# A change to a kernel

A Trainium2 kernel in raw Bass. Each change is traced through the code before it is run; then its result is given, and at the end why.

## The inputs

From the reference program:

~~~python
D_MODEL = 1024
BATCH = 1
SEQ = 256
DEPTH = 1
ATT_HEADS = 8
ATT_KV_HEADS = 2
ATT_HEAD_DIM = 64
ATT_GROUP = ATT_HEADS // ATT_KV_HEADS
WINDOW = 128
BLOCK = 128
ML_HEADS = 4
ML_HEAD_DIM = 128
ML_CHUNK = 64
CONV_WIDTH = 4
MEM_LEN = 256
X_HEADS = 4
X_HEAD_DIM = 128
N_GROUPS = 4
EXPERTS_PER_GROUP = 8
N_EXPERTS = N_GROUPS * EXPERTS_PER_GROUP
TOP_K = 2
D_EXPERT = 512
MOE_BLOCK = 128
EPS = 1e-6
ATT_Q = ATT_HEADS * ATT_HEAD_DIM
ATT_KV = ATT_KV_HEADS * ATT_HEAD_DIM
ML_W = ML_HEADS * ML_HEAD_DIM
MIX_WIDTH = ATT_Q + ML_W
IN_SPLITS = [ATT_Q, ATT_KV, ATT_KV, 2 * ML_W, ML_W, ML_W, 2 * ML_HEADS]
IN_COLS = sum(IN_SPLITS)
IN_OFFSETS = [int(v) for v in np.cumsum(IN_SPLITS)[:-1]]
DEPTH_2 = 2
N_MIXERS = 4
D_FF = 2816
REL_BUCKETS = 32
REL_MAX_DIST = 2048
REL_HEADS = 8
A_HEADS = 8
A_HEAD_DIM = D_MODEL // A_HEADS
IDX_HEADS = 8
IDX_DIM = 64
TOPK_MAX = 256
Q_BLOCK = 128
A_IN = 3 * D_MODEL + IDX_HEADS * IDX_DIM + IDX_DIM + IDX_HEADS
B_CHUNK = 128
B_GROUPS = 8
def setup_inputs(seed=0):
    out = dict(first_inputs(seed))
    for name, value in second_inputs(seed + 1).items():
        if name != "x":
            out[name + "_2"] = value
    return out
def setup_inputs(seed=0):
    import zlib
    import numpy as np
    out = dict(_drawn_inputs(seed))
    spreads = {}
    factors = {'norm_cross': 8.0,
     'norm_mem': 4.162,
     'b_router_group': 16.131,
     'b_router_expert': 4.452,
     'b_b_in_2': 4.06,
     'b_ln_g_2': 3.416,
     'b_ln_b_2': 8.0,
     'norm_ffn': 3.106,
     'b_b_sp_2': 3.334}
    for name, (base, spread) in spreads.items():
        noise = np.random.default_rng([zlib.crc32(name.encode()), seed]).standard_normal(out[name].shape)
        drawn = base * np.exp(spread * noise) if base else spread * noise
        out[name] = __import__('jax').numpy.asarray(drawn.astype(out[name].dtype))
    for name, factor in factors.items():
        out[name] = (out[name] * factor).astype(out[name].dtype)
    return out
~~~

## The kernel

This version passes the check below. Parts that the changes do not touch are left out, as marked.

~~~python
import itertools
import numpy as np
import concourse.bass as bass
from concourse import mybir
from contextlib import ExitStack
F32 = mybir.dt.float32
F32R = mybir.dt.float32r
I32 = mybir.dt.int32
ALU = mybir.AluOpType
ACT = mybir.ActivationFunctionType
AX = mybir.AxisListType
NEG = -1.0e30
# ... lines 13 to 17 left out
CONST_AT = {"ident": (0, 128), "upper": (128, 512), "eye": (640, 512), "causal": (1152, 512),
            "iota": (1664, 32), "ones": (1696, 128), "alibi": (1828, 2048), "places": (3876, 256),
# ... lines 20 to 29 left out
def shape_constants():
# ... lines 31 to 37 left out
    put("upper", np.stack([(p + 128 * j) <= s for j in range(2)], 1).astype(np.float32))
# ... lines 39 to 47 left out
    put("ones", np.ones((128, 128)))
# ... lines 49 to 65 left out
    def at(self, name):
        assert not self.known or name in self.known, name
        return self.sem, self.known.get(name, self.step)
# ... lines 69 to 72 left out
def weight_parts():
    parts, stage = [], {}
    def cols(name, at, c0, c1):
        for k in (0, 4):
            parts.append((4, c1 - c0, [(name, at, 128 * k, c0, c1)]))
    def pair(name, at, c0, u0, n):
        for k in (0, 4):
            parts.append((4, 2 * n, [(name, at, 128 * k, c0, c0 + n), (name, at, 128 * k, u0, u0 + n)]))
    def deep(name, at, r0, nk):
        for k in range(0, nk, 2):
            parts.append((2, 1024, [(name, at, r0 + 128 * k, 0, 1024)]))
    def ffn(name, i, j):
        stage[name] = len(parts)
# ... lines 86 to 89 left out
    def joined(name, at, spans):
        for k in (0, 4):
            parts.append((4, sum(c1 - c0 for c0, c1 in spans), [(name, at, 128 * k, c0, c1) for c0, c1 in spans]))
    stage["in"] = len(parts)
# ... lines 94 to 101 left out
    stage["out"] = len(parts)
    for k in (0, 4):
        for c in (0, 512):
            parts.append((4, 512, [("w_out", (0,), 128 * k, c, c + 512)]))
    stage["cq"] = len(parts)
    cols("w_cq", (0,), 0, 512)
    stage["co"] = len(parts)
    deep("w_co", (0,), 0, 4)
    stage["moe"] = len(parts)
    for e in range(32):
        g = len(parts)
        cols("w_e_gate", (0, e), 0, 512)
        u = len(parts)
        cols("w_e_up", (0, e), 0, 512)
        if 0 < e < 31:
            deep("w_e_down", (0, e - 1), 0, 4)
            parts.append(parts.pop(u + 1))
            stage["down", e - 1] = (u + 1, u + 2)
        stage["gate", e], stage["up", e] = (g, g + 1), (u, len(parts) - 1)
    for e in (30, 31):
        stage["down", e] = (len(parts), len(parts) + 1)
        deep("w_e_down", (0, e), 0, 4)
    ffn("f0", 0, 0)
    stage["a_in"] = len(parts)
    for c in (2048, 3072):
        cols("a_w_in_2", (0,), c, c + 512)
    parts.append((8, 72, [("a_w_in_2", (0,), 0, 3584, 3656)]))
    for c in (0, 512, 1024, 1536, 2560):
        cols("a_w_in_2", (0,), c, c + 512)
    stage["a_out"] = len(parts)
# ... lines 132 to 135 left out
    stage["b_in"] = len(parts)
# ... lines 137 to 140 left out
    stage["b_out"] = len(parts)
# ... lines 142 to 144 left out
    stage["end"] = len(parts)
    return parts, stage
# ... lines 147 to 152 left out
def split_plan(n, spans):
    buffer, left, after, extra = {}, {}, {}, {}
# ... lines 155 to 157 left out
    for j in range(n):
        for x, (start, _) in enumerate(spans):
            if j == start:
                extra[j] = nxt
                buffer[nxt], left[nxt] = SPLIT + x, None
                nxt += 1
        after[j] = None
# ... lines 165 to 168 left out
    return buffer, left, after, extra
STAGES = ("first", "memory", "cross", "moe", "f0", "A", "f1", "f2", "B", "f3", "end")
LANDINGS = ("ident", "cst", "rows", "x0", "x1", "rel", "ones", "mem", "b", "toep", "sel", "gmix", "gmem", "ga", "gl", "gc", "late", "gf", "gn", "gcn", "wr", "xn", "zero", "yy", "bt", "ki",
            "wsp", "bsp", "bcol", "bv", "gain", "out", "w0", "half0", "half1", "park0", "park1", "park2", "park3", "park4", "park5", "w1", "w2", "w3", "w4", "xg0", "xg1", "yd0", "yd1",
            "rest_xg", "rest_w", "rest_yd")
A0 = 32296
class Kernel:
    def __init__(self, nc, ctx, a, out, counts):
        self.nc, self.a, self.out = nc, a, out
        self.base = -(-nc.sbuf_base // 32) * 32
        self.signals, self.counts = {}, counts
        def make(name, step=1):
            self.signals[name] = Signal(ctx.enter_context(nc.semaphore("s_" + name)), counts.get(name, {}), step)
            return self.signals[name]
        self.first, self.memory, self.cross, self.moe, self.f0, self.A, self.f1, self.f2, self.B, self.f3, self.end = [
            Stage(make, n) for n in STAGES]
        self.rest = Stage(make, "rest")
        self.w_hi, self.w_lo, self.w_used = make("w_hi"), make("w_lo"), make("w_used")
        self.d = {n: make("d_" + n, 16) for n in LANDINGS}
        self.parts, self.at = weight_parts()
        first = self.at["moe"]
        self.parked = {first + SPLIT: "park0", first + SPLIT + 1: "park1", first + 7: "park2", first + 8: "park3",
                       first + 12: "park4", first + 13: "park5"}
        self.line = [i for i in range(len(self.parts)) if i not in self.parked]
# ... lines 193 to 199 stand in the diff
        self.rows = at("rows", 1960, 128)
        self.X = at("X", 2088, 2, 1024)
        self.xtmp = at("xtmp", 4136, 2, 512)
        self.small = at("small", 5160, 512)
        self.ring = at("ring", 5672, RING, PART)
        self.XT = (at("XTh", 15912, 8, 256, dtype=F32R), at("XTl", 17960, 8, 256, dtype=F32R))
        self.wh = at("wh", 20008, SPLIT, PART, dtype=F32R)
        self.wl = at("wl", 26152, SPLIT, PART, dtype=F32R)
        self.PS = ctx.enter_context(nc.psum_tensor("PS", [128, 4096], F32))
        self.xn_d = nc.dram_tensor("xn_d", (256, 1024), F32, kind="Internal").ap()
        self.y_d = nc.dram_tensor("y_d", (512, 1024), F32, kind="Internal").ap()
        self.toep = nc.dram_tensor("toep", (8, 128, 512), F32, kind="Internal").ap()
        self.ident, self.iota, self.ones = [self.const(n) for n in ("ident", "iota", "ones")]
        late = self.cst[:, CONST_AT["eye"][0]:CONST_AT["eye"][0] + LATE_W]
        self.late, self.places, self.before, self.slot = late, late[:, 0:256], late[:, 256:288], late[:, 288:296]
        self.ranks, self.odd = late[:, 296:424], late[:, 424:456]
        self.upper = self.const("upper").rearrange("p (j s) -> p j s", j=2)
        self.eye = self.const("eye").rearrange("p (j s) -> p j s", j=2)
        self.causal = self.const("causal").rearrange("p (t s) -> p t s", t=2)
        self.tiny_at = 0
        tiny = self.tiny
        self.sink, self.bgate, self.brout = tiny(8), tiny(8), tiny(36)
        self.rtab, self.mhalf, self.ss, self.rstd = tiny(8), tiny(8), tiny(2), tiny(2)
# ... lines 223 to 230 left out
        here = self.here
        self.MT = (here("MTh", 0, 8, 256, dtype=F32R), here("MTl", 2048, 8, 256, dtype=F32R))
# ... lines 233 to 253 left out
        self.warm = here("warm", 20512, 128)
        self.xsc, self.gcross = here("xsc", 8224, 2, 1024), here("gcross", 10272, 1024)
        self.qrow, self.qcT = here("qrow", 11296, 2, 512), here("qcT", 15392, 4, 256)
        self.Lc, self.pcT = here("Lc", 16416, 2, 4, 256), here("pcT", 18464, 2, 8, 128)
        self.W0 = here("W0", 0, 4096)
        self.xsm = here("xsm", 0, 2, 1024)
        self.PT, self.hotg = here("PT", 1024, 256), here("hotg", 1536, 2, 2, 128)
        self.xg = (here("xg0", 5800, 1024), here("xg1", 2048, 1024))
        self.yy = (here("yy0", 5800, 1024), here("yy1", 2048, 1024), here("yy2", 0, 1024), here("yy3", 3072, 1024))
        self.gffn = here("gffn", 3072, 1024)
        self.gfin = here("gfin", 4096, 1024)
        self.wr = here("wr", 6176, 8, 36)
        self.rt = here("rt", 5408, 2, 36)
        self.both = here("both", 5480, 2, 32, dtype=F32R)
        self.upper_r = at("upper_r", 4136, 2, 256, dtype=F32R)
        self.wk = here("wk", 5544, 4, 2, 32)
        self.Z = here("Z", 5120, 4, 32)
        self.gm = here("gm", 5312, 2, 2)
        self.yr = here("yr", 6824, 2, 1024)
        self.Rk = here("Rk", 6824, 4, 128, dtype=F32R)
        self.H = here("H", 8104, 2, 128)
        self.gs, self.us = here("gs", 8872, 512), here("us", 9384, 512)
# ... lines 276 to 287 stand in the diff
        self.hTm = [[here(f"hTm{x}{h}", 14768 + 1024 * x + 512 * h, 4, 128, dtype=F32R) for h in T] for x in T]
        self.more = (here("moreh", 16816, PART, dtype=F32R), here("morel", 18864, PART, dtype=F32R))
        self.parks = {"park0": here("park0", 14768, PART), "park1": here("park1", 12720, PART),
                      "park2": at("park2", 15912, PART), "park3": at("park3", 17960, PART),
                      "park4": here("park4", 6824, PART), "park5": here("park5", 0, PART)}
        self.hs = here("hs", 0, 4, 256)
        self.hr = here("hr", 1024, 4, 256)
        self.hT = (here("hTh", 2048, 22, 256, dtype=F32R), here("hTl", 7680, 22, 256, dtype=F32R))
        self.xg_ = here("xg_", 18864, 2, 1024)
        self.gain = self.xtmp.rearrange("p a b -> p (a b)")
        self.qA, self.kA = here("qA", 0, 8, 256), here("kA", 2048, 8, 256)
        self.pa = (here("pa0", 0, 1024), here("pa1", 1024, 2048))
        self.vA = here("vA", 4096, 2, 1024)
        self.qi, self.ki, self.ki2 = here("qi", 6144, 4, 256), here("ki", 7168, 256), here("ki2", 7424, 256)
        self.BT = (here("BT0", 7680, 8, 128), here("BT1", 8704, 8, 256))
        self.sc = (here("sc0", 10752, 128), here("sc1", 10880, 256))
        self.w0, self.w1 = here("w0", 11136, 256), here("w1", 11392, 256)
        self.La = (here("La0", 11648, 8, 128), here("La1", 12672, 8, 256))
        self.rb, self.diag = here("rb", 14720, 256), here("diag", 19744, 2, 128)
        self.ident_r = here("ident_r", 14976, 128, dtype=F32R)
        self.mk = (here("mk0", 15104, 128, dtype=F32R), here("mk1", 15232, 256, dtype=F32R))
        self.more_a = (here("more_ah", 6144, PART, dtype=F32R), here("more_al", 8192, PART, dtype=F32R))
        self.uT, self.vv = here("uT", 0, 24, 256), here("vv", 6144, 6, 2, 512)
        self.yT = (here("yTh", 6144, 24, 256, dtype=F32R), here("yTl", 0, 24, 256, dtype=F32R))
# ... lines 312 to 317 left out
    def place(self, name, o, *dims, dtype=F32):
        n = int(np.prod(dims))
        assert self.base + 4 * (o + n) <= self.nc.sbuf_usable_end, name
        return self.nc.alloc_sbuf_tensor_at(name, [128, *dims], dtype, offset=self.base + 4 * o).ap()
    def here(self, name, o, *dims, dtype=F32):
        return self.place(name, A0 + o, *dims, dtype=dtype)
# ... lines 324 to 330 left out
    def bank(self, b, n=512, o=0):
        return self.PS[:, b * 512 + o:b * 512 + o + n]
# ... lines 333 to 335 left out
    def raw(self, i):
        if i in self.parked:
            return self.parks[self.parked[i]]
        return self.ring[:, self.line.index(i) % RING, 0:self.parts[i][0] * self.parts[i][1]]
    def landing(self, i):
        return self.d[self.parked[i] if i in self.parked else f"w{self.line.index(i) % RING}"]
    def part_in(self, i):
        return self.a["wt"][self.part_at[i]:self.part_at[i + 1]].rearrange("(p n) -> p n", p=128)
    def pieces(self, i):
        n, b = self.parts[i][0] * self.parts[i][1], self.buffer[i]
        both = (self.wh[:, b, :], self.wl[:, b, :]) if b < SPLIT else (self.more, self.more_a)[b - SPLIT]
        return [x[:, 0:n] for x in both]
    def weights(self, i):
        return [x.rearrange("p (k n) -> p k n", n=self.parts[i][1]) for x in self.pieces(i)]
def wide(x, n, m):
    return x.unsqueeze(2).broadcast_to([128, n, m])
def load_part(sp, k, i):
    if i >= len(k.parts):
        return
    if k.parked.get(i) in ("park0", "park1"):
        sp.wait_ge(*k.cross.pe.at("pt1"))
    elif k.parked.get(i) in ("park2", "park3"):
        sp.wait_ge(*k.moe.pe.at("lg"))
    elif i in k.parked:
        sp.wait_ge(*k.moe.pe.at("xt0.1g"))
        sp.wait_ge(*k.d["xn"].at("xn"))
    elif i >= RING:
        sp.wait_ge(*k.w_lo.at(k.line[k.line.index(i) - RING]))
    sp.dma_start(k.raw(i), k.part_in(i)).then_inc(*k.landing(i).up(i))
def split_hi(s, k, i):
    if i is None:
        return
    if k.left[i] is not None:
        s.wait_ge(*k.w_used.at(k.left[i]))
    s.wait_ge(*k.landing(i).at(i))
    s.activation(k.pieces(i)[0], k.raw(i), ACT.Copy).then_inc(*k.w_hi.up(i))
def split_lo(v, k, i):
    if i is None:
        return
    v.wait_ge(*k.w_hi.at(i))
    h, l = k.pieces(i)
    v.tensor_tensor(l, k.raw(i), h.bitcast(F32), ALU.subtract).then_inc(*k.w_lo.up(i))
HALVES = (slice(0, 1024), slice(1024, 2048))
def split_half_hi(s, k, i, x):
    s.wait_ge(*(k.landing(i).at(i) if x else k.d[f"half{i}"].at(i)))
    s.activation(k.pieces(i)[0][:, HALVES[x]], k.raw(i)[:, HALVES[x]], ACT.Copy).then_inc(
        *k.w_hi.up(i if x else f"half{i}"))
def split_half_lo(v, k, i, x):
    h, l = [y[:, HALVES[x]] for y in k.pieces(i)]
# ... lines 385 to 409 left out
        mm = pe.transpose(k.bank(entry_bank(h, t, nn), 128, 128 * j), src[:, t, o:o + 128], k.ident)
# ... lines 411 to 430 left out
def plain_half(pe, k, t, nn):
# ... lines 432 to 434 left out
        mm = pe.transpose(k.bank(2 * t + nn, 128, 128 * j), k.X[:, t, o:o + 128], k.ident)
    mm.then_inc(*k.moe.pe.up(f"xt{t}.{nn}"))
def plain_copy(s, k, t, nn):
    s.wait_ge(*k.moe.pe.at(f"xt{t}.{nn}"))
    s.activation(k.xcol[:, 4 * nn:4 * nn + 4, 128 * t:128 * t + 128],
                 k.bank(2 * t + nn).rearrange("p (k i) -> p k i", k=4), ACT.Copy).then_inc(*k.moe.s.up(f"xc{t}.{nn}"))
def moe_squares(s, k, t):
    s.wait_ge(*k.cross.v.at(f"xx{t}.1"))
    s.activation(k.sqm, k.X[:, t, :], ACT.Square, accum_out=k.ss[:, t:t + 1]).then_inc(*k.moe.s.up(f"sq{t}"))
# ... lines 444 to 461 left out
def enter_gpsimd(g, k, m, rstd=None):
    rstd = k.rstd if rstd is None else rstd
    for t in T:
        g.wait_ge(*m.v.at(f"ms{t}"))
        g.tensor_tensor(rstd[:, t:t + 1], rstd[:, t:t + 1], k.mhalf[:, 0:1], ALU.pow).then_inc(*m.g.up(f"rs{t}"))
# ... lines 467 to 565 left out
def warm(pe, k, left, right, b, n):
    for _ in range(n):
        pe.matmul(k.bank(b, 128), lhsT=left, rhs=right, start=True, stop=True)
def first_tensor(pe, k):
    m, PS, bank, XT, MT, M = k.first, k.PS, k.bank, k.XT, k.MT, k.memory
    pe.wait_ge(*m.v.at("warm"))
    warm(pe, k, k.warm, k.warm, 7, 10)
    pe.wait_ge(*k.d["ident"].at("ident"))
    enter_tensor(pe, k, m, 0, 0, k.xs1)
    warm(pe, k, k.warm, k.warm, 7, 4)
# ... lines 576 to 599 left out
    pe.wait_ge(*k.d["ones"].at("ones"))
    pe.wait_ge(*m.v.at("diag1"))
    for t in T:
        mm = pe.matmul(bank(3, 128, 128 * t), lhsT=k.ones, rhs=k.diag[:, t, :], start=True, stop=True)
# ... lines 604 to 618 left out
        mm = pe.transpose(bank(3, 8, 256 + 8 * t), k.gT[0:8, 128 * t:128 * t + 128], k.ident[0:8, 0:8])
# ... lines 620 to 652 left out
    for t in T:
        mm = pe.matmul(bank(7, 128, 128 * t), lhsT=k.ones, rhs=k.diagm[:, t, :], start=True, stop=True)
# ... lines 655 to 672 left out
    for j in T:
        pe.matmul(PS[0:4, 3584:3840], lhsT=gi3[:, j, 0:4], rhs=k.eye[:, j, :], start=j == 0, stop=False)
        mm = pe.matmul(PS[0:4, 3584:3840], lhsT=nlf[:, j, :], rhs=k.upper[:, j, :], start=False, stop=j == 1)
# ... lines 676 to 683 left out
        mm = pe.matmul(PS[:, 2048 + 256 * h:2304 + 256 * h], lhsT=k.sel[:, 128 * h:128 * h + 128], rhs=k.crow,
                       start=True, stop=True)
    for t in T:
        for j in range(t + 1):
            mm = pe.matmul(bank(7, 4, 4 * t), lhsT=k.upper[:, j, 128 * t:128 * t + 128], rhs=lf3[:, j, :], start=j == 0,
# ... lines 689 to 698 left out
        mm = pe.matmul(PS[:, 256 * h:256 * h + 256], lhsT=k.cv[:, h, 128:256], rhs=k.cv[:, 4 + h, :], start=True,
                       stop=True)
# ... lines 701 to 818 left out
    i = k.at["co"]
# ... lines 820 to 840 left out
def first_vector(v, k):
    m, PS, bank, XT, M, c = k.first, k.PS, k.bank, k.XT, k.memory, k.cross
    i = k.at["in"]
    v.memset(k.warm, 0.0).then_inc(*m.v.up("warm"))
    v.memset(k.mhalf, -0.5)
# ... lines 846 to 1079 left out
        v.wait_ge(*c.s.at(f"oh{t}"))
        v.tensor_tensor(l, bank(t).rearrange("p (h s) -> p h s", h=4), h.bitcast(F32), ALU.subtract).then_inc(
            *c.v.up(f"ol{t}"))
    def turned_q(t):
        v.wait_ge(*c.pe.at(f"qt{t}"))
        v.tensor_copy(k.qcT[:, :, 128 * t:128 * t + 128], bank(4 + t).rearrange("p (h s) -> p h s", h=4)).then_inc(
            *c.v.up(f"qt{t}"))
    turned_q(0)
    split_lo(v, k, k.after[i])
    largest(0, 0)
    largest(0, 1)
    turned_q(1)
    for h in range(4):
        share(0, h)
    largest(1, 0)
    for x in T:
        v.wait_ge(*c.pe.at(("ph0", "pt0")[x]))
        v.tensor_copy(k.pcT[:, 0, 4 * x:4 * x + 4].rearrange("p a b -> p (a b)"), bank(2 + x)).then_inc(
            *c.v.up(f"pT0.{x}"))
    largest(1, 1)
    for h in range(4):
# ... lines 1101 to 1106 stand in the diff
    i = k.at["co"]
    for t in T:
        for nn in T:
            v.wait_ge(*(k.w_used.at(i + 1) if t and nn else c.pe.at(f"d{t}.{nn}")))
# ... lines 1111 to 1116 stand in the diff
    s.dma_start(k.gmix, a["norm_mix"].broadcast_to([128, 1024])).then_inc(*k.d["gmix"].up("gmix"))
    s.dma_start(k.rows[0:8, :], a["conv_b"][0].rearrange("(k p) -> k p", p=128)).then_inc(*k.d["rows"].up("convb"))
    s.dma_start(k.rows[8:40, :], a["conv_w"][0].rearrange("w (k p) -> (w k) p", p=128)).then_inc(
        *k.d["rows"].up("convw"))
    i = k.at["in"]
    enter_high(s, k, m, 0, 0, None, (0,))
    for x in T:
        split_half_hi(s, k, 0, x)
    enter_high(s, k, m, 0, 0, None, (1,))
    for x in T:
        split_half_hi(s, k, 1, x)
    enter_high(s, k, m, 1, 0)
    for t in T:
        s.activation(k.xs1[:, t, :], k.X[:, t, :], ACT.Square, accum_out=k.ss[:, t:t + 1]).then_inc(*m.s.up(f"sq{t}"))
    split_hi(s, k, 2)
    split_hi(s, k, k.after[i])
    s.wait_ge(*m.pe.at("frow"))
    s.activation(k.frow, PS[0:8, 3072:3584], ACT.Copy).then_inc(*m.s.up("frow"))
    split_hi(s, k, k.after[i + 1])
    for t in T:
        s.wait_ge(*m.g.at(f"rs{t}"))
# ... lines 1138 to 1187 left out
    s.activation(k.cv, k.cv, ACT.Silu).then_inc(*m.s.up("cv"))
# ... lines 1189 to 1232 left out
        s.activation(k.qrow[:, t, :], bank(t), ACT.Copy).then_inc(*c.s.up(f"q{t}"))
    row(0)
    split_hi(s, k, k.after[i])
    s.wait_ge(*k.d["toep"].at("toep"))
    s.activation(k.upper_r, k.upper, ACT.Copy).then_inc(*k.moe.s.up("upper"))
    row(1)
    for t in T:
        for h in range(4):
            if h % 2 == 0:
                s.wait_ge(*c.v.at(f"nm{t}.{h // 2}"))
            o = 1024 + 2048 * t + 256 * h
            s.activation(k.Lc[:, t, h, :], PS[:, o:o + 256], ACT.Exp, bias=k.mx[:, 4 * t + h:4 * t + h + 1],
                         scale=k.r128[:, t:t + 1], accum_out=k.dn[:, 8 + 4 * t + h:9 + 4 * t + h]).then_inc(
                *c.s.up(f"ex{t}.{h}"))
    def high(t):
        s.wait_ge(*c.pe.at(f"o{t}"))
        s.activation(XT[0][:, 0:4, 128 * t:128 * t + 128], bank(t).rearrange("p (h s) -> p h s", h=4),
                     ACT.Copy).then_inc(*c.s.up(f"oh{t}"))
    high(0)
    s.wait_ge(*c.pe.at("pt1"))
# ... lines 1253 to 1258 stand in the diff
def first_gpsimd(g, k):
# ... lines 1260 to 1267 stand in the diff
                           ("bre", k.brout[:, 4:36], a["b_router_expert"].broadcast_to([128, 32]))):
        g.dma_start(dst, src).then_inc(*k.d["b"].up(name))
    enter_gpsimd(g, k, m)
    g.wait_ge(*m.pe.at("gc"))
    g.dma_start(k.alibi_flat, a["cst"][:, KEPT_W:KEPT_W + 2048]).then_inc(*k.d["b"].up("alibi"))
    g.dma_start(k.attg, a["norm_att_out"].broadcast_to([128, 512])).then_inc(*k.d["ga"].up("ga"))
    g.wait_ge(*m.s.at("frow"))
    g.dma_start(k.toep, k.frow.unsqueeze(1).broadcast_to([8, 128, 512])).then_inc(*k.d["toep"].up("toep"))
    g.dma_start(k.mlg, a["norm_ml_out"].broadcast_to([128, 512])).then_inc(*k.d["gl"].up("gl"))
    enter_gpsimd(g, k, M, k.rstdm)
    g.wait_ge(*m.pe.at("sc1"))
    g.dma_start(k.sel, a["hot"][32:36]).then_inc(*k.d["sel"].up("sel"))
    g.dma_start(k.y_d, a["zero"].broadcast_to([512, 1024])).then_inc(*k.d["zero"].up("zero"))
    g.wait_ge(*m.pe.at("pt1.8"))
    g.dma_start(k.gcross, a["norm_cross"].broadcast_to([128, 1024])).then_inc(*k.d["gc"].up("gc"))
    g.wait_ge(*m.pe.at("crow"))
    g.dma_start(k.late, a["cst"][:, LATE_AT:LATE_AT + LATE_W]).then_inc(*k.d["late"].up("late"))
    g.wait_ge(*m.v.at("ams"))
    g.tensor_tensor(k.ra, k.ra, k.mhalf[:, 0:2], ALU.pow).then_inc(*m.g.up("ars"))
    g.wait_ge(*m.pe.at("qkm"))
    g.dma_start(k.wr[:, :, 0:4], a["w_router_group"][0].rearrange("(k p) n -> p k n", p=128)).then_inc(
        *k.d["wr"].up("wrg"))
    g.dma_start(k.wr[:, :, 4:36], a["w_router_expert"][0].rearrange("(k p) n -> p k n", p=128)).then_inc(
        *k.d["wr"].up("wre"))
    for t in T:
        q4 = k.sq[:, 4 * t:4 * t + 4]
        g.wait_ge(*m.v.at(f"hq{t}"))
        g.tensor_tensor(q4, q4, k.mhalf[:, 0:4], ALU.pow).then_inc(*m.g.up(f"hr{t}"))
# ... lines 1296 to 1298 left out
def first_sync(sp, k):
    a = k.a
    sp.dma_start(k.X[:, 0, :], a["x"][0, 0:128, :]).then_inc(*k.d["x0"].up(0))
    sp.dma_start(k.cst[:, 0:128], a["cst"][:, 0:128]).then_inc(*k.d["ident"].up("ident"))
    for i in T:
        for x in T:
            sp.dma_start(k.raw(i)[:, HALVES[x]], k.part_in(i)[:, HALVES[x]]).then_inc(
                *(k.landing(i).up(i) if x else k.d[f"half{i}"].up(i)))
    sp.dma_start(k.X[:, 1, :], a["x"][0, 128:256, :]).then_inc(*k.d["x1"].up(1))
    load_part(sp, k, 2)
    ones = CONST_AT["iota"][0]
    sp.dma_start(k.cst[:, ones:KEPT_W], a["cst"][:, ones:KEPT_W]).then_inc(*k.d["ones"].up("ones"))
    load_part(sp, k, 3)
    sp.dma_start(k.gmem, a["norm_mem"].broadcast_to([128, 1024])).then_inc(*k.d["gmem"].up("gmem"))
    sp.dma_start(k.mem, a["mem"][0].rearrange("(t p) n -> p t n", p=128)).then_inc(*k.d["mem"].up("mem"))
    load_part(sp, k, 4)
    sp.dma_start(k.cst[:, 128:ones], a["cst"][:, 128:ones]).then_inc(*k.d["cst"].up("cst"))
    for i in range(5, k.at["moe"]):
        load_part(sp, k, i)
def moe_tensor(pe, k):
    m, bank = k.moe, k.bank
    def logits(t, j0, j1):
# ... lines 1321 to 1328 stand in the diff
    logits(0, 0, 2)
    plain_half(pe, k, 1, 1)
    logits(0, 2, 8).then_inc(*m.pe.up("lg0"))
    logits(1, 0, 8).then_inc(*m.pe.up("lg"))
# ... lines 1333 to 1339 stand in the diff
        mm = pe.matmul(bank(0, 32, 32 * t), lhsT=k.upper_r[:, j, 128 * t:128 * t + 128], rhs=k.both[:, j, :],
                       start=False, stop=(t, j) == (1, 1))
    mm.then_inc(*m.pe.up("ranks"))
    for j in range(2):
        mm = pe.matmul(bank(1, 32), lhsT=k.upper_r[:, 0, 128:256], rhs=k.both[:, j, :], start=j == 0, stop=j == 1)
    mm.then_inc(*m.pe.up("counts"))
    warm(pe, k, k.ones, k.upper[:, 0, 0:128], 3, 6)
    for t in T:
        pe.wait_ge(*m.s.at(f"xn{t}"))
        pe.wait_ge(*m.v.at(f"H{t}"))
    for q in T:
        for x in range(4):
            o = 128 * (4 * q + x)
            for t in T:
                mm = pe.matmul(bank(6 + q, 128, 128 * x), lhsT=k.xsm[:, t, o:o + 128], rhs=k.H[:, t, :], start=t == 0,
                               stop=t == 1)
        mm.then_inc(*m.pe.up(f"xt0.{q}g"))
    slots_tensor(pe, k, m, k.odp)
def slots_tensor(pe, k, m, od, p=""):
    pe.wait_ge(*m.v.at(p + "Rk"))
    out = k.bank(2, 2 * od.shape[3]).rearrange("p (n x) -> p n x", n=2)
    for q in range(4):
        mm = pe.matmul(out, lhsT=k.Rk[:, q, :], rhs=od[:, q], start=q == 0, stop=q == 3)
    mm.then_inc(*m.pe.up(p + "slots"))
COMBINED = (0, 1, 6, 7)
def experts_tensor(pe, k):
    m, bank = k.moe, k.bank
    def turn_x(j):
        pe.wait_ge(*k.d[f"xg{j % 2}"].at(j))
        for q in T:
            for x in range(4):
                o = 128 * (4 * q + x)
                mm = pe.transpose(bank(6 + q, 128, 128 * x), k.xg[j % 2][:, o:o + 128], k.ident)
            mm.then_inc(*m.pe.up(f"xt{j}.{q}g"))
    def part(i, e, b, p):
        pe.wait_ge(*k.w_lo.at(i))
        w = k.weights(i)
        for j in range(4):
            kk = 4 * p + j
            for n in T:
                mm = pe.matmul(bank(b), lhsT=k.xgT[e // 2 % 2][:, kk, e % 2, :], rhs=w[n][:, j, :],
                               start=(kk, n) == (0, 0), stop=(kk, n) == (7, 1))
        mm.then_inc(*k.w_used.up(i))
    def fold(src, b, name):
        for j in range(4):
            mm = pe.matmul(bank(b, 64, 64 * j), lhsT=src[:, 128 * j:128 * j + 128], rhs=k.fold, start=True, stop=True)
# ... lines 1386 to 1393 stand in the diff
        if e:
            pe.wait_ge(*m.v.at(f"pr{e - 1}"))
        fold(k.us, 3, f"fu{e}")
    def down(e):
        if e % 2 == 0 and e:
            pe.wait_ge(*m.s.at(f"yb{e // 2 - 1}"))
        pe.wait_ge(*m.v.at(f"hl{e}"))
        if e < 2:
            pe.wait_ge(*m.g.at("hz11"))
        for p, i in enumerate(k.at["down", e]):
            pe.wait_ge(*k.w_lo.at(i))
            w = k.weights(i)
            for nn in range(2):
                for j in range(2):
                    kk = 2 * p + j
                    mm = rows_of(pe, bank(4 + nn), k.hTm[e % 2], kk, 0, w, j, 512 * nn, 512 * nn + 512,
                                 (e % 2, kk) == (0, 0), (e % 2, kk) == (1, 3))
                if (e, p, nn) == (31, 1, 0):
                    mm.then_inc(*m.pe.up("y31"))
            mm.then_inc(*k.w_used.up(i))
    for e in range(32):
# ... lines 1415 to 1425 left out
        if e == 10:
            pe.wait_ge(*m.v.at("hotg"))
            for x in T:
                for t in T:
                    mm = pe.matmul(bank(6, 128, 256 * x + 128 * t), lhsT=k.ones, rhs=k.hotg[:, x, t, :], start=True,
# ... lines 1431 to 1439 left out
        if 0 < e < 31:
            down(e - 1)
# ... lines 1442 to 1444 left out
    down(30)
    pe.wait_ge(*m.v.at("PT1"))
    down(31)
# ... lines 1448 to 1454 left out
def moe_vector(v, k):
    m, bank = k.moe, k.bank
    st, wk = k.st, k.wk
    split_lo(v, k, k.after[k.at["co"]])
# ... lines 1459 to 1469 left out
        io, before = [x[:, 0:n].unsqueeze(1).broadcast_to([128, 2, n]) for x in (k.iota, k.before)]
# ... lines 1471 to 1530 left out
    slots_lists(v, k, m, k.lists)
    split_lo(v, k, k.after[k.at["co"] + 1])
# ... lines 1533 to 1536 left out
def slots_lists(v, k, m, lists, p=""):
    v.wait_ge(*m.pe.at(p + "slots"))
    n = lists.shape[1]
    v.tensor_scalar(k.none[:, 0:n], k.bank(2, n), 0.0, float(NONE), ALU.is_equal, ALU.mult).then_inc(*m.v.up(p + "none"))
    v.wait_ge(*m.v.at(p + "none"))
    v.scalar_tensor_tensor(lists, k.bank(2, n), -1.0, k.none[:, 0:n], ALU.add, ALU.add).then_inc(*m.v.up(p + "lists"))
def seats_high(s, k, j, q):
    m = k.moe
# ... lines 1545 to 1547 left out
    elif j:
        s.wait_ge(*k.w_lo.at(k.at["moe"] + SPLIT + 1))
    s.activation(k.xgT[j % 2][:, 4 * q:4 * q + 4, :, 0:64], k.bank(6 + q).rearrange("p (k e i) -> p k e i", k=4, e=2),
                 ACT.Copy).then_inc(*m.s.up(f"xh{j}.{q}g"))
def seats_low(v, k, j, q):
    m, x = k.moe, k.xgT[j % 2][:, 4 * q:4 * q + 4]
    v.wait_ge(*m.s.at(f"xh{j}.{q}g"))
    v.tensor_tensor(x[:, :, :, 64:128], k.bank(6 + q).rearrange("p (k e i) -> p k e i", k=4, e=2),
                    x[:, :, :, 0:64].bitcast(F32), ALU.subtract).then_inc(*m.v.up(f"xl{j}.{q}g"))
def seats(x, e):
    return x[:, :, 64 * (e % 2):64 * (e % 2) + 64]
def experts_vector(v, k):
    m, bank = k.moe, k.bank
    def product(e):
        v.wait_ge(*m.s.at(f"si{e}"))
        v.wait_ge(*m.pe.at(f"fu{e}"))
        if e:
            v.wait_ge(*m.v.at(f"hl{e - 1}"))
        v.tensor_tensor(k.pr, k.sg, bank(3, 256), ALU.mult).then_inc(*m.v.up(f"pr{e}"))
    def low(e):
        h, l = [seats(x, e) for x in k.hTm[e % 2]]
# ... lines 1569 to 1575 stand in the diff
            product(e - 1)
            split_lo(v, k, k.after[k.at["up", e - 1][1]])
            low(e - 1)
        split_lo(v, k, k.after[g[0]])
        if e % 2 and e < 31:
            for q in T:
                seats_low(v, k, e // 2 + 1, q)
        split_lo(v, k, k.after[g[1]])
        if e < 31:
            split_lo(v, k, k.after[u[0]])
        if 0 < e < 31:
            for i in k.at["down", e - 1]:
                split_lo(v, k, k.after[i])
        if e == 9:
            gates_vector(v, k)
        if e == 10:
            v.wait_ge(*m.pe.at("gates"))
            for x in T:
                p = slice(64 * x, 64 * x + 64)
                v.scalar_tensor_tensor(k.PT[p, :], k.places[p, :], k.tok[p, :], bank(6, 256, 256 * x)[p, :],
                                       ALU.is_equal, ALU.mult).then_inc(*m.v.up(f"PT{x}"))
# ... lines 1597 to 1607 left out
def gates_vector(v, k):
    m, o1, o2 = k.moe, k.wk[:, 2, :, :], k.wk[:, 3, :, :]
# ... lines 1610 to 1634 left out
                *m.v.up("hotg" if x and t else f"hotg{x}.{t}"))
    v.wait_ge(*k.d["gf"].at("gf"))
    v.wait_ge(*k.d["gain"].at("f0"))
    v.tensor_tensor(k.gain, k.gain, k.gfin, ALU.mult).then_inc(*m.v.up("gain"))
def moe_scalar(s, k):
    m, PS = k.moe, k.PS
    ex, e1 = k.gx, k.st[:, 2:4]
    split_hi(s, k, k.after[k.at["co"]])
    plain_copy(s, k, 1, 0)
    moe_squares(s, k, 1)
    plain_copy(s, k, 1, 1)
    for t in T:
        s.wait_ge(*m.g.at(f"rs{t}"))
        s.wait_ge(*m.v.at(f"xg{t}.1"))
        s.activation(k.xsm[:, t, :], k.xsm[:, t, :], ACT.Copy, scale=k.rstd[:, t:t + 1]).then_inc(*m.s.up(f"xn{t}"))
    split_hi(s, k, k.after[k.at["co"] + 1])
    s.wait_ge(*m.v.at("gx"))
    s.activation(ex, ex, ACT.Exp).then_inc(*m.s.up("gx"))
    s.wait_ge(*m.v.at("ed"))
    s.activation(e1, e1, ACT.Exp).then_inc(*m.s.up("ed"))
    for q in T:
# ... lines 1656 to 1662 stand in the diff
            s.wait_ge(*m.pe.at(f"fg{e - 1}"))
        s.activation(k.gs, bank(0), ACT.Copy).then_inc(*m.s.up(f"gs{e}"))
    def up(e):
        s.wait_ge(*k.w_used.at(k.at["up", e][1]))
        if e:
            s.wait_ge(*m.pe.at(f"fu{e - 1}"))
        s.activation(k.us, bank(1), ACT.Copy).then_inc(*m.s.up(f"us{e}"))
    def silu(e):
        s.wait_ge(*m.pe.at(f"fg{e}"))
        if e:
            s.wait_ge(*m.v.at(f"pr{e - 1}"))
        s.activation(k.sg, bank(2, 256), ACT.Silu).then_inc(*m.s.up(f"si{e}"))
    def high(e):
        s.wait_ge(*m.v.at(f"pr{e}"))
        if e >= 2:
            s.wait_ge(*k.w_used.at(k.at["down", e - 2][1]))
        s.activation(seats(k.hTm[e % 2][0], e), k.pr.rearrange("p (k i) -> p k i", k=4), ACT.Copy).then_inc(
            *m.s.up(f"hh{e}"))
    def rows(j):
        for nn in T:
            s.wait_ge(*(m.pe.at("y31") if (j, nn) == (15, 0) else k.w_used.at(k.at["down", 2 * j + 1][1])))
            if j >= 2:
                s.wait_ge(*k.d[f"yd{j % 2}"].at(j - 2))
            elif (j, nn) == (0, 0):
                s.wait_ge(*k.w_lo.at(k.at["moe"] + 12))
            s.activation(k.yr[:, j % 2, 512 * nn:512 * nn + 512], bank(4 + nn), ACT.Copy).then_inc(
                *m.s.up(f"y{'ab'[nn]}{j}"))
    for e in range(32):
# ... lines 1691 to 1703 left out
        if 0 < e < 31:
            for i in k.at["down", e - 1]:
                split_hi(s, k, k.after[i])
                if e == 30 and i == k.at["down", e - 1][0]:
# ... lines 1708 to 1716 left out
def moe_gpsimd(g, k):
    m = k.moe
# ... lines 1719 to 1732 left out
def experts_gpsimd(g, k):
    m = k.moe
    g.wait_ge(*m.g.at("xz1"))
    g.wait_ge(*k.d["xn"].at("xn"))
    g.wait_ge(*m.v.at("lists"))
# ... lines 1738 to 1741 left out
    g.wait_ge(*k.w_lo.at(k.at["moe"] + SPLIT))
# ... lines 1743 to 1758 left out
def rest_tensor(pe, k):
    m, bank = k.rest, k.bank
    xT = k.yr[:, 1, :]
    pe.wait_ge(*k.moe.v.at("xl0.1g"))
    for b, e, n in ROUNDS:
# ... lines 1764 to 1768 left out
        for j in range(8):
            mm = pe.transpose(bank(6 + j // 4, 128, 128 * (j % 4)), k.rest_x[:, 128 * j:128 * j + 128], k.ident)
# ... lines 1771 to 1790 left out
def rest_vector(v, k):
    m, bank = k.rest, k.bank
    xT, odd = k.yr[:, 1, :], k.df[:, 0:4]
    for b, e, n in ROUNDS:
# ... lines 1795 to 1798 left out
        elif e == 0:
            v.tensor_scalar(k.rk, k.rk, -128.0, None, ALU.add).then_inc(*m.v.up("rk1"))
        if e == 0:
            slots_ranks(v, k, m, m.v.at(f"rk{b}"), k.places[:, 1:129], f"b{b}.")
            slots_lists(v, k, m, k.lists2, f"b{b}.")
        v.wait_ge(*m.pe.at(f"xt{n}"))
        v.tensor_copy(xT, k.PS[:, 3072:4096]).then_inc(*m.v.up(f"xT{n}"))
        v.wait_ge(*m.s.at(f"si{n}"))
        v.wait_ge(*m.pe.at(f"u{n}.1"))
        v.tensor_tensor(k.us, k.gs, bank(1), ALU.mult).then_inc(*m.v.up(f"pr{n}"))
        v.wait_ge(*m.pe.at(f"ht{n}"))
        v.tensor_copy(xT[:, 0:512], bank(2)).then_inc(*m.v.up(f"hT{n}"))
        v.wait_ge(*m.pe.at(f"d{n}"))
        v.tensor_copy(k.yr[:, 0, :], k.PS[:, 2048:3072]).then_inc(*m.v.up(f"y{n}"))
        v.wait_ge(*k.d["rest_yd"].at(n))
def rest_scalar(s, k):
    m = k.rest
    for b, e, n in ROUNDS:
        s.wait_ge(*m.pe.at(f"u{n}.0"))
        s.activation(k.gs, k.bank(0), ACT.Silu).then_inc(*m.s.up(f"si{n}"))
    s.wait_ge(*k.d["rest_yd"].at(63))
# ... lines 1820 to 1825 stand in the diff
        if n:
            g.wait_ge(*k.d["rest_yd"].at(n - 1))
        g.indirect_dma_start(out=k.rest_x, out_offset=None, in_=k.xn_d,
                             in_offset=bass.IndirectOffsetOnAxis(ap=k.gix2[:, e:e + 1], axis=0), bounds_check=255,
                             oob_is_err=False).then_inc(*k.d["rest_xg"].up(n))
        g.wait_ge(*m.v.at(f"y{n}"))
        g.indirect_dma_start(out=k.y_d, out_offset=bass.IndirectOffsetOnAxis(ap=k.six2[:, e:e + 1], axis=0),
                             in_=k.yr[:, 0, :], in_offset=None, bounds_check=511,
                             oob_is_err=False).then_inc(*k.d["rest_yd"].up(n))
    g.wait_ge(*k.d["rest_yd"].at(63))
def rest_sync(sp, k):
    m = k.rest
    sp.wait_ge(*k.d["xn"].at("xn"))
    sp.wait_ge(*k.moe.g.at("xz1"))
    sp.wait_ge(*k.moe.pe.at("xt0.1g"))
    for b, e, n in ROUNDS:
        for q, name in enumerate(("gate", "up", "down")):
            if q:
                sp.wait_ge(*m.pe.at(f"u{n}.{q - 1}"))
            elif n:
                sp.wait_ge(*m.pe.at(f"d{n - 1}"))
            for x, i in enumerate(k.at[name, e]):
                sp.dma_start(k.W0[:, PART * x:PART * x + PART], k.part_in(i)).then_inc(
                    *k.d["rest_w"].up((n, q) if x else (n, q, x)))
    sp.wait_ge(*k.d["rest_yd"].at(63))
def moe_settled(eng, k):
# ... lines 1852 to 1858 stand in the diff
    split_hi(s, k, k.after[c])
    enter_high(s, k, m, 1, 0)
    for t in T:
        s.wait_ge(*k.moe.v.at(f"x{t}.1"))
        s.activation(k.xg_[:, t, :], k.X[:, t, :], ACT.Square, accum_out=k.ss[:, t:t + 1]).then_inc(*m.s.up(f"sq{t}"))
    for t in T:
        s.wait_ge(*m.v.at(f"xf{t}"))
        s.activation(k.xg_[:, t, :], k.X[:, t, :], ACT.Square, accum_out=k.ss2[:, t:t + 1]).then_inc(*m.s.up(f"sf{t}"))
def moe_end_vector(v, k):
    m = k.moe
    v.wait_ge(*m.v.at("xy1.1"))
    def entered(t, nn):
# ... lines 1871 to 1877 stand in the diff
    enter_low(v, k, k.f0, 0, 0)
    split_lo(v, k, k.after[b])
    entered(1, 0)
    entered(1, 1)
    enter_low(v, k, k.f0, 1, 0)
    split_lo(v, k, k.after[c])
    m = k.f0
    for t in T:
        v.wait_ge(*m.s.at(f"sq{t}"))
        v.tensor_tensor(k.X[:, t, :], k.X[:, t, :], k.gfin, ALU.mult).then_inc(*m.v.up(f"xf{t}"))
    v.tensor_scalar(k.r1, k.ss, 1.0 / 1024, 1e-6, ALU.mult, ALU.add).then_inc(*m.v.up("ms"))
    v.wait_ge(*m.g.at("r1"))
    v.wait_ge(*m.s.at("sf1"))
    for n in T:
        v.tensor_tensor(k.ss2, k.ss2, k.r1, ALU.mult).then_inc(*m.v.up(f"sr{n}"))
        v.wait_ge(*m.v.at(f"sr{n}"))
    v.tensor_scalar(k.ss2, k.ss2, 1.0 / 1024, 1e-6, ALU.mult, ALU.add).then_inc(*m.v.up("mf"))
    for t in T:
        v.tensor_scalar(k.X[:, t, :], k.X[:, t, :], k.r1[:, t:t + 1], None, ALU.mult).then_inc(*m.v.up(f"x{t}"))
    v.wait_ge(*m.g.at("r2"))
    v.tensor_tensor(k.rstd, k.ss2, k.r1, ALU.mult).then_inc(*m.v.up("rs"))
def moe_end_gpsimd(g, k):
    m = k.f0
    g.wait_ge(*m.v.at("ms"))
    g.tensor_tensor(k.r1, k.r1, k.mhalf[:, 0:2], ALU.pow).then_inc(*m.g.up("r1"))
    g.wait_ge(*m.v.at("mf"))
    g.tensor_tensor(k.ss2, k.ss2, k.mhalf[:, 0:2], ALU.pow).then_inc(*m.g.up("r2"))
# ... lines 1905 to 1929 left out
def ffn_vector(v, k, m, i, h, nxt):
# ... lines 1931 to 1937 left out
    for c in range(11):
# ... lines 1939 to 1941 left out
        for t in T:
            slot = 2 * (c % 2) + t
            v.wait_ge(*m.s.at(f"si{c}.{t}"))
# ... lines 1945 to 1952 left out
def ffn_scalar(s, k, m, i, h, nxt, factor):
# ... lines 1954 to 1960 left out
    for c in range(11):
# ... lines 1962 to 1967 left out
        for t in T:
            if c >= 2:
                s.wait_ge(*m.v.at(f"pr{c - 2}.{t}"))
            s.activation(k.hs[:, 2 * (c % 2) + t, :], k.bank(g + 2 * (c % 2) + t, 256), ACT.Silu,
                         scale=k.rstd[:, t:t + 1]).then_inc(*m.s.up(f"si{c}.{t}"))
# ... lines 1973 to 2004 left out
def a_tensor(pe, k, nxt):
    m, PS, XT, bank = k.A, k.PS, k.XT, k.bank
# ... lines 2007 to 2010 left out
    for t in T:
        mm = pe.matmul(bank(3, 128, 128 * t), lhsT=k.ones, rhs=k.diag[:, t, :], start=True, stop=True)
# ... lines 2013 to 2016 left out
        mm = cols_of(pe, k, 2, XT, kk, k.weights(i + 4), kk, 0, 72, kk == 0, kk == 7)
# ... lines 2018 to 2031 left out
        mm = pe.transpose(bank(3, 8, 8 * t), k.ki[64:72, 128 * t:128 * t + 128], k.ident[64:72, 64:72])
# ... lines 2033 to 2093 left out
    i = k.at["a_out"]
# ... lines 2095 to 2117 left out
def a_vector(v, k, nxt):
    m, PS, XT, bank = k.A, k.PS, k.XT, k.bank
# ... lines 2120 to 2246 left out
    i = k.at["a_out"]
    low(1)
    split_lo(v, k, k.extra[i])
# ... lines 2250 to 2265 left out
def a_scalar(s, k, nxt):
# ... lines 2267 to 2308 left out
    i = k.at["a_out"]
    high(1)
    split_hi(s, k, k.extra[i])
# ... lines 2312 to 2329 left out
def b_tensor(pe, k, nxt):
    m, bank, XT = k.B, k.bank, k.XT
# ... lines 2332 to 2341 left out
    for t in T:
        mm = pe.matmul(bank(3, 128, 128 * t), lhsT=k.ones, rhs=k.diagb[:, t, :], start=True, stop=True)
    mm.then_inc(*m.pe.up("rb"))
    for n in range(1, 6):
# ... lines 2346 to 2355 left out
        if n == 1:
            pe.wait_ge(*m.v.at("wst1"))
            for q in T:
                mm = pe.matmul(bank(q), lhsT=k.ones, rhs=k.wst[:, 4 * q:4 * q + 4, :].rearrange("p a b -> p (a b)"),
# ... lines 2360 to 2389 left out
def b_vector(v, k, nxt):
    m, bank = k.B, k.bank
# ... lines 2392 to 2395 left out
    for n in range(6):
        split_lo(v, k, k.after[i + 2 * n])
        if n == 0:
            for q in T:
                v.wait_ge(*m.pe.at(f"wst{q}"))
                v.tensor_tensor(k.wst[:, 4 * q:4 * q + 4, :], bank(q).rearrange("p (k i) -> p k i", k=4),
                                k.upper[:, 0, 0:128].unsqueeze(1).broadcast_to([128, 4, 128]), ALU.mult).then_inc(
# ... lines 2403 to 2545 left out
def b_gpsimd(g, k):
# ... lines 2547 to 2557 left out
    for t in T:
        var = k.mv[:, 2 * t + 1:2 * t + 2]
        g.wait_ge(*m.v.at(f"var{t}"))
        g.tensor_tensor(var, var, k.mhalf[:, 0:1], ALU.pow).then_inc(*m.g.up(f"sd{t}"))
# ... lines 2562 to 2643 left out
def sync_program(sp, k):
    first_sync(sp, k)
    ahead = k.at["moe"] + SPLIT + RING + 4
    for i in range(k.at["moe"], ahead):
# ... lines 2648 to 2651 left out
    for i in range(ahead, len(k.parts)):
# ... lines 2653 to 2683 left out
def kernel(**inputs):
# ... lines 2685 to 2688 left out
    arrays.update(in_cst=cst, in_hot=hot, in_zero=np.zeros((1, 1024), np.float32), in_wt=packed_weights(inputs))
    counts = {}
    for _ in range(2):
        nc = _bacc.Bacc("TRN2", target_bir_lowering=False, num_devices=1)
        a = {n[3:]: nc.dram_tensor(n, v.shape, mybir.dt.from_np(v.dtype), kind="ExternalInput").ap()
# ... lines 2694 to 2698 left out
~~~

## The check

Each version is built for the chip and then run in the instruction-level simulator with its race detector on. The run must end, and the outputs must be finite and agree with the reference within bounds. A version can fail by a data race, a semaphore race, a deadlock, NaN or inf, wrong values, a read of memory that it has not written, or a refusal by the build. The simulator fills memory that was never written with NaN and refuses most reads of bytes that still belong to an earlier tile.

## Change 1, to the kernel above

~~~diff
--- before.py
+++ after.py
@@ -193,7 +193,7 @@
         self.part_at = [0] + list(itertools.accumulate(128 * nk * w for nk, w, _ in self.parts))
         n_end = self.at["f0"] - 4
         self.buffer, self.left, self.after, self.extra = split_plan(
-            len(self.parts), ((self.at["moe"], n_end), (self.at["a_out"], self.at["a_out"])))
+            len(self.parts), ((self.at["co"], n_end), (self.at["a_out"], self.at["a_out"])))
         at = self.place
         self.cst = at("cst", 0, KEPT_W)
         self.gcol = at("gcol", 1832, 128)
@@ -276,12 +276,13 @@
         self.sg, self.pr = here("sg", 9896, 256), here("pr", 10152, 256)
         self.fold = here("fold", 10408, 64)
         self.od, self.odp = here("od", 9896, 2, 4, 32, dtype=F32R), here("odp", 10152, 4, 2, 16, dtype=F32R)
-        self.wrg, self.sqm = here("wrg", 6464, 8, 36), here("sqm", 8872, 1024)
+        self.wrg_flat, self.sqm = here("wrg", 6464, 384), here("sqm", 8872, 1024)
+        self.wrg = self.wrg_flat[:, 0:288].rearrange("p (k n) -> p k n", n=36)
         self.xcol = at("xcol", 15912, 8, 256)
         self.ints = here("ints", 10528, 72, dtype=I32)
         self.lists, self.most = self.ints[:, 0:32], self.ints[:, 64:65]
         self.six, self.gix, self.tok = self.ints[:, 0:16], self.ints[:, 16:32], here("tok", 10600, 1)
-        self.lists2, self.rest_x = here("ints2", 17840, 64, dtype=I32), here("rest_x", 16816, 1024)
+        self.lists2, self.rest_x = here("ints2", 5120, 64, dtype=I32), here("rest_x", 5800, 1024)
         self.none = here("none", 5320, 64)
         self.six2, self.gix2 = self.lists2[:, 0:32], self.lists2[:, 32:64]
         self.xgT = [here(f"xgT{x}", 10672 + 2048 * x, 8, 2, 128, dtype=F32R) for x in T]
@@ -1101,6 +1102,7 @@
         share(1, h)
     low(0)
     v.wait_ge(*k.d["wr"].at("wre"))
+    v.memset(k.wrg_flat[:, 288:384], 0.0)
     v.tensor_tensor(k.wrg, k.wr, wide(k.col("ffn", 0, 8), 8, 36), ALU.mult).then_inc(*k.moe.v.up("wrg"))
     split_lo(v, k, k.after[i + 1])
     low(1)
@@ -1111,6 +1113,8 @@
             add_rows(v, k, c, f"xx{t}.{nn}", t, nn, 4 + 2 * t + nn)
         for nn in T:
             enter_gain(v, k, k.moe, t, nn, c.v.at(f"xx{t}.{nn}"), k.d["gn"].at("gn"), k.gffn, k.xsm)
+        if t == 0:
+            split_lo(v, k, k.extra[i])
         enter_mean(v, k, k.moe, t)
 def first_scalar(s, k):
     m, PS, bank, a, XT, M, c = k.first, k.PS, k.bank, k.a, k.XT, k.memory, k.cross
@@ -1253,6 +1257,7 @@
     s.activation(k.pcT[:, 1].rearrange("p a b -> p (a b)"), PS[:, 3072:4096], ACT.Copy).then_inc(*c.s.up("pT1"))
     split_hi(s, k, k.after[i + 1])
     high(1)
+    split_hi(s, k, k.extra[k.at["co"]])
     moe_squares(s, k, 0)
     for nn in T:
         plain_copy(s, k, 0, nn)
@@ -1260,8 +1265,8 @@
     m, a, M, c = k.first, k.a, k.memory, k.cross
     g.dma_start(k.rtab[0:32, :], a["rel_table_2"]).then_inc(*k.d["rel"].up("rtab"))
     g.dma_start(k.hot, a["hot"][0:32]).then_inc(*k.d["rel"].up("hot"))
+    g.wait_ge(*k.landing(1).at(1))
     g.dma_start(k.rows[40:48, :], a["norm_ffn"][0].rearrange("(k p) -> k p", p=128)).then_inc(*k.d["gcn"].up("gcn"))
-    g.wait_ge(*k.landing(1).at(1))
     for name, dst, src in (("sink", k.sink, a["att_sinks"].broadcast_to([128, 8])),
                            ("bgate", k.bgate, a["b_gates"].broadcast_to([128, 8])),
                            ("brg", k.brout[:, 0:4], a["b_router_group"].broadcast_to([128, 4])),
@@ -1321,8 +1326,8 @@
         for j in range(j0, j1):
             if j % 4 == 0:
                 pe.wait_ge(*m.s.at(f"xc{t}.{j // 4}"))
-            mm = pe.matmul(bank(5 - t, 36), lhsT=k.xcol[:, j, 128 * t:128 * t + 128], rhs=k.wrg[:, j, :], start=j == 0,
-                           stop=j == 7)
+            mm = pe.matmul(bank(5 - t, 128), lhsT=k.xcol[:, j, 128 * t:128 * t + 128],
+                           rhs=k.wrg_flat[:, 36 * j:36 * j + 128], start=j == 0, stop=j == 7)
         return mm
     plain_half(pe, k, 1, 0)
     pe.wait_ge(*m.v.at("wrg"))
@@ -1333,7 +1338,7 @@
     pe.wait_ge(*k.d["late"].at("late"))
     pe.matmul(bank(0, 64).rearrange("p (t x) -> p t x", t=2), lhsT=k.ones, rhs=k.odd.unsqueeze(1).broadcast_to([128, 2, 32]),
               start=True, stop=False)
-    warm(pe, k, k.ones, k.upper[:, 0, 0:128], 3, 19)
+    warm(pe, k, k.ones, k.upper[:, 0, 0:128], 3, 12)
     pe.wait_ge(*m.s.at("upper"))
     pe.wait_ge(*m.v.at("both"))
     for t, j in ((0, 0), (1, 0), (1, 1)):
@@ -1386,8 +1391,7 @@
         mm.then_inc(*m.pe.up(name))
     def fold_gate(e):
         pe.wait_ge(*m.s.at(f"gs{e}"))
-        if e:
-            pe.wait_ge(*m.s.at(f"si{e - 1}"))
+        pe.wait_ge(*(m.s.at(f"si{e - 1}") if e else m.v.at("lists")))
         fold(k.gs, 2, f"fg{e}")
     def fold_up(e):
         pe.wait_ge(*m.s.at(f"us{e}"))
@@ -1569,7 +1573,6 @@
         v.wait_ge(*m.s.at(f"hh{e}"))
         v.tensor_tensor(l, k.pr.rearrange("p (k i) -> p k i", k=4), h.bitcast(F32), ALU.subtract).then_inc(
             *m.v.up(f"hl{e}"))
-    split_lo(v, k, k.extra[k.at["moe"]])
     for e in range(32):
         g, u = k.at["gate", e], k.at["up", e]
         if e:
@@ -1656,7 +1659,7 @@
         seats_high(s, k, 0, q)
 def experts_scalar(s, k):
     m, bank = k.moe, k.bank
-    split_hi(s, k, k.extra[k.at["moe"]])
+    s.activation(k.sg[:, 0:1], k.mhalf[:, 0:1], ACT.Silu)
     def gate(e):
         s.wait_ge(*k.w_used.at(k.at["gate", e][1]))
         if e:
@@ -1820,6 +1823,7 @@
 def rest_gpsimd(g, k):
     m = k.rest
     g.wait_ge(*k.d["zero"].at("zero"))
+    g.wait_ge(*k.moe.g.at("xz1"))
     for b, e, n in ROUNDS:
         if e == 0:
             g.wait_ge(*m.v.at(f"b{b}.lists"))
@@ -1852,7 +1856,7 @@
     eng.wait_ge(*k.moe.v.at("most"))
 def moe_end_scalar(s, k):
     m = k.f0
-    a, b, c = k.at["down", 30] + k.at["down", 31][0:1]
+    a, b, c = k.at["down", 30][0:1] + k.at["down", 31]
     split_hi(s, k, k.after[a])
     enter_high(s, k, m, 0, 0)
     split_hi(s, k, k.after[b])
@@ -1871,7 +1875,7 @@
         v.wait_ge(*m.pe.at(f"c{t}.{nn}"))
         add_rows(v, k, m, f"x{t}.{nn}", t, nn, COMBINED[2 * t + nn])
         enter_gain(v, k, k.f0, t, nn, m.v.at(f"x{t}.{nn}"), m.v.at("gain"))
-    a, b, c = k.at["down", 30] + k.at["down", 31][0:1]
+    a, b, c = k.at["down", 30][0:1] + k.at["down", 31]
     entered(0, 0)
     entered(0, 1)
     split_lo(v, k, k.after[a])
~~~

### Trace

1. The hunks in order.
   - `split_plan`'s first span starts at `at["co"]`, not `at["moe"]`.
   - `wrg` becomes a view of `wrg_flat`, 384 words at 6464.
   - `lists2` moves to 5120 and `rest_x` to 5800.
   - Vector gets a memset of `wrg_flat[:, 288:384]`, and `split_lo` of the extra part in the `t == 0` trip.
   - Scalar gets `split_hi(extra[co])` after `high(1)`.
   - GpSimd's `landing(1)` wait moves ahead of the `gcn` load.
   - Logits become 128 columns wide, in banks 5 and 4.
   - Warm matmuls into bank 3 go from 19 to 12.
   - `fold_gate(0)` waits for `lists`.
   - Both old extra splits leave the expert programs; scalar gets a one-column Silu into `sg`.
   - `rest_gpsimd` waits for `xz1`.
   - `moe_end_*` uses different `a, b, c`.

2. Split order. `deep("w_co", (0,), 0, 4)` makes two parts, so moe = co+2. With three ordinary buffers, the part after co's first three is co+3 = moe+1, and that becomes `extra[co]`. Then `after[co]` = moe+2, `after[co+1]` = moe+3, `after[moe]` = moe+4. Formerly they were moe+1, moe+2, extra moe+3, then moe+4. From moe on, the distance is four in both versions. Scalar order is `after[cq+1]` = moe, then moe+1, moe+2, moe+3, and vector has the same order. No part is lost at the removed calls.

3. End of the span. The 32 experts have 6 parts each, 192 in all, so f0 = moe+192. The extra buffer holds parts congruent to moe+1 modulo 4. f0-3 = moe+189 is congruent to 1, and it is `down 30[1]`. That part should have no successor. The new tuple is f0-4, f0-2, f0-1, which skips exactly it. Previously f0-1 = moe+191 (3 modulo 4) was the retiring part and was skipped. Retirement lines 165-168 are left out, but both tuples agree with retirement by buffer. The three successors are f0, f0+1, f0+2 in order, consistent with `enter_high`/`enter_low` placed between them.

4. Does the early split overwrite live cross data? `moreh` is 16816..18864 and `morel` 18864..20912. They cover most of `Lc` (16416..18464), all of `pcT` (18464..20512), and `warm` (20512..20640). Scalar's `high(1)` does `s.wait_ge(*c.pe.at(f"o{t}"))` with t = 1 before the split. The second output product follows the transposes of `Lc` and reads `pcT`. The Trainium skill's TensorE page says matmuls complete in program order, so o1 covers both, and the early use of `warm`. Vector's `share` writes feed those transposes. Vector's `split_lo` writes `morel` only after `w_hi.at(i)`, which scalar raised after o1. Those known accesses are closed.

5. Can that split deadlock? Ring size is (15912-5672)/2048 = 5. The load of moe+1 waits `w_lo` of moe-4 = co-2, split earlier. Vector's wait for `w_hi` of moe+1 comes after `xx0.1`; scalar raises that `w_hi` before it waits on `xx0.1` in `moe_squares`. There is no cycle. Part moe+3 is `park0`, loaded after `pt1`; its split in `moe_scalar` needs `w_used` of co+1 only. `experts_gpsimd` waits `w_lo` of moe+SPLIT, now raised earlier in `moe_vector`, so zeroing `hTm` over `park0` remains protected.

6. The wider logits. j = 7 reads columns 252..380, inside 384. Columns 288..380 come from the memset, so they are written. Is the memset visible to PE without its own increment? It precedes the `wrg` product on vector; the VectorE page describes a drain before the next operation starts, and the increment sits on the later one. `pe.wait_ge(*m.v.at("wrg"))` follows. The output width 128 stays in one bank, and the added columns are not named in any printed read. The first 36 columns had the same bank ordering before. Operand legality is unchanged.

7. The pad occupies 6752..6848. It touches `yr`, `Rk` and `park4` from 6824. `park4` loads after `xt0.1g`, which follows the logits on PE. `Rk` needs routing results that depend on the logits. Earlier owners from the cross stage would be in left-out lines 233-253; the printed ones there (`xsc` from 8224, `gcross`, `qrow`) do not reach it. No printed conflict.

8. Bank 2 at expert 0. Slot results in bank 2 are read by `slots_lists`. The fold writes bank 2 after gate work and perhaps one up part. Part moe+2 is now split before the lists rather than after, so an old implied order may vanish. The new `m.v.at("lists")` restores it explicitly. `lists` needs slots, already issued earlier on PE, so it cannot cycle. `gs0` needs `w_used` of gate 0, which follows the slot matmuls on PE.

9. The early Silu writes `sg[:, 0:1]` at 9896, also the first column of `od` (9896..10152). Could vector still be using `od`? The slot matmuls of `moe_tensor` use `odp` at 10152, not `od`. Scalar has passed `seats_high(0, 1)`, which follows `xt0.1g`, and PE waited for `H0` and `H1` first. If `od` is built and folded into `odp` before H, it is ordered; if after, `xt0.1g` does not order it. Vector lines 1471-1530 are left out, so this stays open without a finding. `sqm` ends at 9896 and does not overlap. The input `mhalf` was written at the start, and the value is finite.

10. Rest path. `rest_x` had to leave 16816 because part moe+1 now lives there. At 5800..6824 it shares space with `xg0`, `wr` and `wrg`. `rest_gpsimd` now waits `xz1`. A rest round reaches its gather after `b0.lists`, which follows the routing logits. `lists2` at 5120..5184 shares with `Z` (5120..5248), whose uses are not printed; `none` at 5320..5384 is disjoint.

11. The `gcn` load is only delayed until part 1 has landed, a sync-queue DMA independent of GpSimd. Its semaphore is its own. Fewer warm matmuls in bank 3 change timing only.

12. Weighing: the riskiest new access is the split over `Lc` and `pcT`, closed by scalar's wait on `o1` in `high(1)`. The rotated end tuple and the `lists` wait match the new buffer phase exactly. The remaining doubt is a data race from the Silu column over `od` or from the pad, both resting on unseen lines. The forecast is a pass.

Verdict before the run: it passes the check (chance of passing: 77 in 100).

### Result

The version failed with a data race.

~~~text
RaceCondition: Single-core race (core 0)
WRITE(park4_153) without proper synchronization with prior op READ(Rk_124) which is PE instruction #1108, but this WRITE is only synchronized with PE instructions through #1107. The current op is SDMA packets on HWDGE queue of SP (qSPDynamicHW) engines 0,1,2,3,4,5,6,7,8,9,10,11,12,13,14,15 (#45 on engine 0).
Prior Instruction I-1460 :  PE Matmult wait:S[s_moe_vector]>=43 out=[dt.float32@PS_set+1024:[[4096, 128], [1, 32]]] in=[dt.float32r@odp_132_set:[[128, 128], [1, 32]], dt.float32r@Rk_124_set:[[512, 128], [1, 128]]] start_tensor_calc=True stop_tensor_calc=False tile_size=(128, 128) tile_position=(0, 0) 
Current Instruction I-20257 :  SP DMACopy wait:S[s_d_xn]>=16 out=[dt.float32@park4_153_set:[[2048, 128], [1, 2048]]] in=[dt.float32@in_wt_set+9183232:[[2048, 128], [1, 2048]]] queue=qSPDynamicHW mode=Copy oob_is_err=True cce_op=AluOpType.bypass single_packet=False ant_dge_precooked=True  update:S[s_d_park4]+=16
~~~

## Trying a fix

The message sets the `park4` load's WRITE against matmul #1108 reading `Rk`; the load is ordered only through #1107. Both tiles start at 6824. `load_part` waits for `xt0.1g`, but `slots_tensor` reads `Rk` after that increment. Step 7 ordered `Rk`'s making, not its reading. Formerly ring part moe+11 waited for `w_lo` of moe+2, split as `after[co+1]` behind `slots_lists`; moe+12, `park4`, likely followed in SP order. Starting the span at `at["co"]` makes moe+2 `after[co]`, split before the lists. The load needs its own wait: `slots` counts all four matmuls and follows `xt0.1g`, so it replaces it. The new Silu likewise has no printed wait for vector's work on `od`; a wait for `lists` closes step 9's doubt.

~~~diff
--- before.py
+++ after.py
@@ -359,5 +359,5 @@
         sp.wait_ge(*k.moe.pe.at("lg"))
     elif i in k.parked:
-        sp.wait_ge(*k.moe.pe.at("xt0.1g"))
+        sp.wait_ge(*k.moe.pe.at("slots"))
         sp.wait_ge(*k.d["xn"].at("xn"))
     elif i >= RING:
@@ -1660,4 +1660,5 @@
 def experts_scalar(s, k):
     m, bank = k.moe, k.bank
+    s.wait_ge(*k.moe.v.at("lists"))
     s.activation(k.sg[:, 0:1], k.mhalf[:, 0:1], ACT.Silu)
     def gate(e):
~~~

`slots` is raised by the last matmul of `moe_tensor` that reads `Rk`, so both late parks land after it. Neither wait should deadlock: the slot matmuls need no part from moe+12 on, and scalar's earlier splits are issued before it waits for `lists`. No tile, part or increment count changes. What remains is another order that the old split position gave silently, perhaps in left-out lines; a pass is likelier than not. Chance of passing: 77 in 100.

The patched version passed the check.

The pass confirms that no reported race is left with both waits in; the patched version was not run on a chip. The `slots` wait cures the fault. The `lists` wait before the Silu rests on left-out lines, was not tested alone and may order more than needed. In `load_part`, a wait for `lists` would serve too, since `slots_lists` waits for `slots`.

## Why change 1 failed

The deciding rule is that a load into shared bytes whose last reader is a matmul needs a wait that covers that matmul. The fault is the missing wait in `load_part`. Before the change, the ring's reuse wait probably gave that order, indirectly. A chip would be exposed too: no wait holds the load until the slot matmuls have read `Rk`. The weights could replace words not yet read.

The trace in hindsight. Step 7 had the pair in hand: "It touches `yr`, `Rk` and `park4` from 6824. `park4` loads after `xt0.1g`". It tested that wait only against the logits and the new pad.

Step 8 noted that `moe`+2 is "now split before the lists rather than after, so an old implied order may vanish", but followed this only for PSUM bank 2. Step 5 checked the ring wait of `moe`+1 for deadlock and asked no more of the ring waits. The printed `load_part`, `ahead` and the order in `moe_vector` point to the loss, though lines 2648 to 2651 of `sync_program` are left out.

Step 6 rested the memset's visibility on the drain. The VectorE page says the drain is "**not** a data-visibility fence", so that reason was unsound. The patched version keeps this memset and its simulator run raised nothing; the chip case was not run.

Step 12 put the remaining doubt on the Silu column and the pad. The message names neither, and the forecast of a pass was wrong.

To carry over. When a change moves a ring part's split earlier, list every load or other instruction that waits on its `w_lo` and what is queued behind it, then check that each aliased buffer's last reader is still covered by some wait, direct or through a chain of waits.
